# A change to a kernel

A Trainium2 kernel in Tile for eight cores. Each change is traced through the code before it is run; then its result is given, and at the end why.

## The inputs

From the reference program:

~~~python
D_MODEL = 1024
BATCH = 1
SEQ = 512
DEPTH = 1
RET_HEADS = 4
RET_QK_DIM = 128
RET_V_DIM = 256
RET_CHUNK = 128
RET_QK_WIDTH = RET_HEADS * RET_QK_DIM
RET_V_WIDTH = RET_HEADS * RET_V_DIM
ROPE_BASE = 10000.0
SGU_GROUPS = 4
SGU_GROUP_DIM = 256
SGU_CHUNK = 128
SGU_WIDTH = SGU_GROUPS * SGU_GROUP_DIM
IN_WIDTHS = (RET_QK_WIDTH, RET_QK_WIDTH, RET_V_WIDTH, RET_V_WIDTH, SGU_WIDTH, SGU_WIDTH, D_MODEL, D_MODEL)
IN_WIDTH = 7168
IN_SPLITS = (512, 1024, 2048, 3072, 4096, 5120, 6144)
PEER_HEADS = 8
PEER_N_KEYS = 128
PEER_N_EXPERTS = PEER_N_KEYS * PEER_N_KEYS
PEER_KEY_DIM = 256
PEER_HALF = PEER_KEY_DIM // 2
PEER_TOPK = 16
PEER_TOKEN_BLOCK = 128
N_MOD = 6
EPS = 1e-6
kernel_name = "hybrid_retention_sgu_peer_block"
_first_inputs = setup_float32
_narrow_inputs = setup_float32
~~~

The reference program's inputs, by name, type and shape, before any split over the cores:

~~~text
x: bfloat16 [1, 512, 1024]
c: bfloat16 [1, 1024]
w_ada: bfloat16 [1, 1024, 6144]
b_ada: bfloat16 [1, 6144]
norm1_g: bfloat16 [1, 1024]
w_in: bfloat16 [1, 1024, 7168]
ret_gn_g: bfloat16 [1, 1024]
sgu_ln_g: bfloat16 [1, 1024]
sgu_ln_b: bfloat16 [1, 1024]
sgu_w: bfloat16 [1, 4, 128, 128]
sgu_b: bfloat16 [1, 4, 128]
w_ret_out: bfloat16 [1, 1024, 1024]
w_sgu_out: bfloat16 [1, 1024, 1024]
w_out: bfloat16 [1, 1024, 1024]
norm2_g: bfloat16 [1, 1024]
peer_w_q: bfloat16 [1, 1024, 2048]
peer_sub_keys: bfloat16 [1, 8, 2, 128, 128]
peer_u: bfloat16 [1, 16384, 1024]
peer_v: bfloat16 [1, 16384, 1024]
final_g: bfloat16 [1024]
~~~

## The kernel

This version passes the check below.

~~~python
import math
import ml_dtypes
import numpy as np
import concourse.bass as bass
from concourse import mybir
F32 = mybir.dt.float32
BF = mybir.dt.bfloat16
U32 = mybir.dt.uint32
U16 = mybir.dt.uint16
AF = mybir.ActivationFunctionType
OP = mybir.AluOpType
AX = mybir.AxisListType
ALL = [list(range(8))]
EPS = 1e-6
NEG = -3.0e38
def input_shard_spec():
    e8 = ("core_a", "core_b", "hbm")
    e4 = ("core_a", "core_b")
    return {
        "ret_gn_g": (None, e8),
        "sgu_ln_g": (None, e8),
        "sgu_ln_b": (None, e8),
        "sgu_w": (None, e4, None, None),
        "sgu_b": (None, e4, None),
        "peer_w_q": (None, None, e8),
        "peer_sub_keys": (None, e8, None, None, None),
        "peer_u": (None, e8, None),
        "peer_v": (None, e8, None),
    }
def _tables():
    bf = ml_dtypes.bfloat16
    t = {}
    t["id_f"] = np.eye(128, dtype=np.float32)
    pos = np.arange(512, dtype=np.float32)
    inv = (10000.0 ** (-np.arange(64, dtype=np.float32) * 2.0 / 128)).astype(np.float32)
    ang = pos[:, None] * inv[None, :]
    cs = np.stack([np.cos(ang), np.sin(ang)], 1).astype(np.float32)
    t["rot"] = np.ascontiguousarray(cs.reshape(4, 128, 2, 64).transpose(1, 2, 0, 3))
    gam = 1.0 - 2.0 ** (-5.0 - np.arange(4, dtype=np.float64))
    j = np.arange(128)[:, None]
    t["tri"] = (np.arange(128)[None, :] >= j).astype(np.float32)
    gp = np.stack([gam[r // 2] ** (pos - 256) for r in range(8)])
    gt = np.stack([gp * 128 ** -0.5, 1.0 / gp], 1).reshape(8, 2, 4, 128)
    t["gam"] = np.ascontiguousarray(gt.transpose(0, 3, 1, 2).reshape(8, 128, 8)).astype(np.float32)
    t["cb"] = np.ascontiguousarray(np.stack(
        [np.eye(128), np.tril(np.ones((128, 128))), np.tile(np.arange(128.0)[None], (128, 1))], 1
    )).astype(np.float32).astype(bf)
    sel = np.zeros((128, 8, 128), np.float32)
    for R in range(8):
        for tt in range(16):
            for b in range(8):
                sel[R * 16 + tt, b, tt * 8 + b] = 1.0
    t["sel"] = sel.astype(bf)
    m = np.arange(128)
    t["same"] = (m[:, None] // 8 == m[None, :] // 8).astype(np.float32) / 1024.0
    t["blk"] = (np.arange(8)[:, None] == m[None, :] % 8).astype(np.float32)
    return t
GROUPS = [(0, 1, 16), (1, 2, 8), (2, 3, 5), (3, 4, 4), (4, 5, 3), (5, 8, 2), (8, 16, 1)]
NC_ = 50
def kernel(tc, ins, outs):
    nc = tc.nc
    V, S, T, P, D = nc.vector, nc.scalar, nc.tensor, nc.gpsimd, nc.sync
    out = outs[0]
    tabs = {k: nc.inline_tensor(v, name="tab_" + k) for k, v in _tables().items()}
    def tt(o, a, b, op, eng=None):
        return (eng or V).tensor_tensor(out=o, in0=a, in1=b, op=op)
    def ts(o, a, s1, s2, op0, op1=None, eng=None):
        if op1 is None:
            return (eng or V).tensor_scalar(out=o, in0=a, scalar1=s1, scalar2=None, op0=op0)
        return (eng or V).tensor_scalar(out=o, in0=a, scalar1=s1, scalar2=s2, op0=op0, op1=op1)
    def act(o, i, f, **kw):
        return S.activation(out=o, in_=i, func=f, **kw)
    def mm(o, l, r, start, stop):
        return T.matmul(o, l, r, start=start, stop=stop)
    def coll(o, i, pre=None, post=None, **kw):
        with tc.collective(replica_groups=ALL, shared_outs=[o], sems=1) as cc:
            (recv,) = cc.sems
            if pre:
                pre()
            inc = cc.remote_dma_broadcast_einops(o, i, remote_sem=recv, **kw)
            if post:
                post()
            cc.wait_inc(recv, inc, acquire=[o])
    with (
        tc.sbuf_pool(name="cst", bufs=1) as cp,
        tc.sbuf_pool(name="big", bufs=1) as bp,
        tc.psum_pool(name="ps", bufs=4) as pp,
        nc.allow_non_contiguous_dma(reason="small strided vectors"),
        tc.manual_schedule(engines=None),
    ):
        cur = {}
        def at(region, name, shape, dt):
            size = int(np.prod(shape[1:])) * mybir.dt.size(dt)
            size = (size + 31) // 32 * 32
            base, end = REG[region]
            off = cur.get(region, base)
            cur[region] = off + size
            assert off + size <= end, (region, name, off + size, end)
            return bp.tile(shape, dt, name=name, offset=off)
        K = 1024
        REG = {
            "ut": (0, 32 * K),
            "p1": (32 * K, 100 * K),
            "w3": (100 * K, 148 * K),
            "px": (32 * K, 50 * K),
            "v": (32 * K, 64 * K),
            "p4": (64 * K, 84 * K),
            "rx": (148 * K, 156 * K),
            "tk": (64 * K, 70 * K),
            "fc": (96 * K, 100 * K),
            "hA": (84 * K, 92 * K),
            "ql": (92 * K, 96 * K),
        }
        def ct(name, shape, dt):
            return cp.tile(shape, dt, name=name)
        def ps(shape, dt=F32, tag="ps", bufs=None, name="pst"):
            if tag in ("pg", "pu"):
                bufs = 2
            return pp.tile(shape, dt, name=name, tag=tag, bufs=bufs)
        cT = ct("cT", [128, 8], BF)
        D.dma_start(out=cT[:], in_=ins["c"][0].rearrange("(p k) -> p k", k=8))
        x = at("p1", "x", [128, 4, 1024], BF)
        xv = ins["x"][0].rearrange("(c p) d -> p c d", p=128)
        wada1 = at("p1", "wada1", [128, 8, 256], BF)
        wa = ins["w_ada"][0].rearrange("(p k) n -> p k n", k=8)
        cb = ct("cb", [128, 3, 128], BF)
        D.dma_start(out=x[:, 0, :], in_=xv[:, 0, :])
        D.dma_start(out=cb[:], in_=tabs["cb"][:, :, :])
        D.dma_start(out=x[:, 1, :], in_=xv[:, 1, :])
        idb, tril, iota = cb[:, 0, :], cb[:, 1, :], cb[:, 2, :]
        pid = D.partition_id()
        for z in range(2):
            D.dma_start(out=wada1[:, 4 * z:4 * z + 4], in_=wa[:, 4 * z:4 * z + 4, bass.ds(pid * 256, 256)])
        bada = ct("bada", [1, 768], BF)
        D.dma_start(out=bada[:, 0:256], in_=ins["b_ada"][:, bass.ds(pid * 256, 256)])
        D.dma_start(out=x[:, 2, :], in_=xv[:, 2, :])
        D.dma_start(out=x[:, 3, :], in_=xv[:, 3, :])
        grow = ct("grow", [16, 128], BF)
        for z, key in enumerate(("norm1_g", "norm2_g")):
            D.dma_start(out=grow[8 * z:8 * z + 8, :], in_=ins[key][0].rearrange("(k p) -> k p", p=128))
        junk = at("p1", "junk", [128, 2, 1024], BF)
        diag = at("p1", "diag", [128, 4, 2, 128], BF)
        w1 = at("p1", "w1", [128, 8, 512], BF)
        wi = ins["w_in"][0].rearrange("(k p) n -> p k n", p=128)
        hd = pid // 2
        def load_w1(s, off):
            D.dma_start(out=w1[:, :, s * 128:(s + 1) * 128], in_=wi[:, :, bass.ds(off, 128)])
        load_w1(0, pid * 128 + 4096)
        tri = ct("tri", [128, 128], F32)
        gmt = ct("gmt", [128, 2, 4], F32)
        gng = ct("gng", [128, 1], BF)
        lng = ct("lng", [128, 128], BF)
        lnb = ct("lnb", [128, 128], BF)
        ws = ct("ws", [128, 128], BF)
        bs = ct("bs", [1, 128], BF)
        D.dma_start(out=lng[:], in_=ins["sgu_ln_g"][:, :].to_broadcast([128, 128]))
        D.dma_start(out=lnb[:], in_=ins["sgu_ln_b"][:, :].to_broadcast([128, 128]))
        D.dma_start(out=tri[:], in_=tabs["tri"][:, :])
        rot = at("p1", "rot", [128, 2, 4, 64], F32)
        w2 = at("p1", "w2", [128, 8, 512], BF)
        xl = ct("xl", [64, 1024], BF)
        wada2 = at("p1", "wada2", [128, 8, 384], BF)
        wada3 = ct("wada3", [128, 8, 128], BF)
        def loads_p1():
            load_w1(1, pid * 128 + 1024)
            D.dma_start(out=gng[:], in_=ins["ret_gn_g"].rearrange("o p -> p o"))
            load_w1(2, hd * 128)
            D.dma_start(out=gmt[:].rearrange("p a i -> p (a i)"), in_=tabs["gam"][bass.ds(pid, 1)].rearrange("o p n -> (o p) n"))
            load_w1(3, hd * 128 + 512)
            D.dma_start(out=rot[:], in_=tabs["rot"][:, :, :, :])
            D.dma_start(out=bs[:], in_=ins["sgu_b"][0])
            D.dma_start(out=w2[:, :, 0:128], in_=wi[:, :, bass.ds(pid * 128 + 3072, 128)])
            D.dma_start(out=bada[:, 256:640], in_=ins["b_ada"][:, bass.ds(pid * 384 + 2048, 384)])
            for z in range(2):
                D.dma_start(out=w2[:, 4 * z:4 * z + 4, 256:512], in_=wi[:, 4 * z:4 * z + 4, bass.ds(pid * 256 + 5120, 256)])
            D.dma_start(out=bada[:, 640:768], in_=ins["b_ada"][:, bass.ds(pid * 128 + 5120, 128)])
            D.dma_start(out=w2[:, :, 128:256], in_=wi[:, :, bass.ds(pid * 128 + 2048, 128)])
            D.dma_start(out=ws[:], in_=ins["sgu_w"][0, 0])
            for z in range(4):
                D.dma_start(out=wada2[:, 2 * z:2 * z + 2], in_=wa[:, 2 * z:2 * z + 2, bass.ds(pid * 384 + 2048, 384)])
            load_w("wsg", "w_sgu_out", 1)
        w3 = {}
        for nm, key in (("wsg", "w_sgu_out"), ("wr", "w_ret_out"), ("wo", "w_out")):
            w3[nm] = at("w3", nm, [128, 8, 1024], BF)
        wsg, wr, wo = w3["wsg"], w3["wr"], w3["wo"]
        UT = at("ut", "UT", [128, 16, 8, 128], BF)
        upv = ins["peer_u"][0].rearrange("(t p) (k d) -> p t k d", p=128, k=8)
        vpv = ins["peer_v"][0].rearrange("(t p) d -> p t d", p=128)
        ukeys = ct("ukeys", [128, 2, 128], BF)
        wq = ct("wq", [128, 8, 256], BF)
        idf = ct("idf", [128, 128], F32)
        sel = ct("sel", [128, 8, 128], BF)
        same = ct("same", [128, 128], F32)
        blk = ct("blk", [8, 128], F32)
        fgr = ct("fgr", [8, 128], BF)
        def load_w(nm, key, parts, ks=range(8)):
            src = ins[key][0].rearrange("(k p) n -> p k n", p=128)
            h = 128 // parts
            for k in ks:
                for z in range(parts):
                    D.dma_start(out=w3[nm][z * h:z * h + h, k, :], in_=src[z * h:z * h + h, k, :])
        def loads_w3():
            load_w("wr", "w_ret_out", 1, range(5))
            D.dma_start(out=xl[:], in_=ins["x"][0][bass.ds(pid * 64, 64), :])
        def loads_u():
            load_w("wo", "w_out", 1)
            D.dma_start(out=wq[:], in_=ins["peer_w_q"][0].rearrange("(k p) n -> p k n", p=128))
            D.dma_start(out=ukeys[:], in_=ins["peer_sub_keys"][0, 0].rearrange("h n c -> n h c"))
            D.dma_start(out=idf[:], in_=tabs["id_f"][:, :])
            D.dma_start(out=blk[:], in_=tabs["blk"][:, :])
            D.dma_start(out=fgr[:], in_=ins["final_g"].rearrange("(b n) -> b n", n=128))
            for t in range(6):
                D.dma_start(out=UT[:, t], in_=upv[:, t])
        def loads_v(Vt):
            for t in range(6, 12):
                D.dma_start(out=UT[:, t], in_=upv[:, t])
            D.dma_start(out=wada3[:], in_=wa[:, :, bass.ds(pid * 128 + 5120, 128)])
            for t in range(12, 16):
                D.dma_start(out=UT[:, t], in_=upv[:, t])
            for t in range(16):
                D.dma_start(out=Vt[:, t, :], in_=vpv[:, t, :])
            D.dma_start(out=sel[:], in_=tabs["sel"][:, :, :])
            D.dma_start(out=same[:], in_=tabs["same"][:, :])
        ut_next = [0]
        def u_tiles(n, engs, both=False):
            for z in range(n):
                t = ut_next[0]
                if t >= 16:
                    return
                ut_next[0] += 1
                pu = ps([128, 8, 128], BF, tag="pg" if both and t % 2 else "pu", name="put")
                for k in range(8):
                    T.transpose(pu[:, k, :], UT[:, t, k, :], idb)
                if engs[z % len(engs)] is V:
                    V.tensor_copy(UT[:, t], pu[:])
                else:
                    act(UT[:, t], pu[:], AF.Copy)
        epst = ct("epst", [128, 1], F32)
        V.memset(epst[:], EPS)
        onesb = ct("onesb", [128, 128], BF)
        V.memset(onesb[:], 1.0)
        o256 = ct("o256", [128, 128], BF)
        V.memset(o256[:], 1.0 / 256)
        o1024 = ct("o1024", [128, 128], BF)
        V.memset(o1024[:], 1.0 / 1024)
        wsrc = ct("wsrc", [128, 512], BF)
        V.memset(wsrc[:], 0.0)
        def warm(n):
            pd = ps([128, 512], name="pd")
            for _ in range(n):
                mm(pd[:], wsrc[:, 0:128], wsrc[:], True, True)
        def rsqrt_newton(dst, src, sh, name):
            xx = ct(name + "_x", sh, F32)
            y = ct(name + "_y", sh, F32)
            a = ct(name + "_a", sh, F32)
            ts(xx[:], src, EPS, None, OP.add)
            yield
            ts(y[:].bitcast(U32), xx[:].bitcast(U32), 1, None, OP.logical_shift_right)
            yield
            ts(y[:].bitcast(U32), y[:].bitcast(U32), -1.0, float(0x5F3759DF), OP.mult, OP.add)
            yield
            for it in range(2):
                tt(a[:], xx[:], y[:], OP.mult)
                yield
                V.scalar_tensor_tensor(out=a[:], in0=a[:], scalar=-0.5, in1=y[:], op0=OP.mult, op1=OP.mult)
                yield
                V.scalar_tensor_tensor(out=(dst if it == 1 else y[:]), in0=a[:], scalar=1.5, in1=y[:],
                                       op0=OP.add, op1=OP.mult)
                yield
        def run(*gens):
            gens = list(gens)
            while gens:
                for g in list(gens):
                    if next(g, "end") == "end":
                        gens.remove(g)
        def lnexp_table():
            return S.preload_act_table_set("natural_log_exp_and_others")
        def lnexp(dst, src, bias, scale=1.0):
            act(dst, src, AF.Ln, bias=bias, scale=scale)
            act(dst, dst, AF.Exp, scale=-0.5)
        lnexp_table()
        csg = ct("csg", [128, 8], F32)
        act(csg[:], cT[:], AF.Exp, scale=-1.0)
        ca = ct("ca", [128, 8], F32)
        ts(csg[:], csg[:], 1.0, None, OP.add)
        V.reciprocal(out=csg[:], in_=csg[:])
        tt(ca[:], csg[:], cT[:], OP.mult)
        chl = ct("chl", [128, 8, 2], BF)
        V.tensor_copy(chl[:, :, 0], ca[:])
        tt(chl[:, :, 1], ca[:], chl[:, :, 0], OP.subtract)
        one0 = ct("one0", [1, 2], BF)
        V.memset(one0[:], 0.0)
        V.memset(one0[:, 0:1], 1.0)
        def mod_part(w, nb, boff, name, tag="ps"):
            pm = ps([128, nb, 2], name="pm" + name, tag=tag)
            for b in range(nb):
                for k in range(8):
                    mm(pm[:, b, :], w[:, k, b * 128:(b + 1) * 128], chl[:, k, :], k == 0, False)
                mm(pm[:, b, :], bada[:, boff + b * 128:boff + (b + 1) * 128], one0[:], False, True)
            return pm
        warm(9)
        ssq = ct("ssq", [128, 2, 4], F32)
        rst = ct("rst", [128, 4], F32)
        ngT = ct("ngT", [128, 16], F32)
        mine1 = ct("mine1", [128, 2], F32)
        hT = at("p1", "hT", [128, 8, 512], BF)
        allm = ct("allm", [128, 8, 2], F32)
        m1 = allm[:].rearrange("p r f -> p (r f)")
        s1 = m1[:, 0:8]
        a1 = ct("a1", [128, 8], F32)
        pxs = {}
        def row_sq(i):
            act(junk[:, 0, 0:512], x[:, i, 0:512], AF.Square, accum_out=ssq[:, 0, i:i + 1])
            V.scalar_tensor_tensor(out=junk[:, 1, 0:512], in0=x[:, i, 512:1024], scalar=1.0 / 1024, in1=x[:, i, 512:1024],
                                   op0=OP.mult, op1=OP.mult, accum_out=ssq[:, 1, i:i + 1])
        tot = ct("tot", [128, 4], F32)
        def row_rst(i):
            V.scalar_tensor_tensor(out=tot[:, i:i + 1], in0=ssq[:, 0, i:i + 1], scalar=1.0 / 1024, in1=ssq[:, 1, i:i + 1],
                                   op0=OP.mult, op1=OP.add)
            lnexp(rst[:, i:i + 1], tot[:, i:i + 1], epst[:])
        def row_diag(i):
            ts(diag[:, i, 0, :], idb, rst[:, i:i + 1], None, OP.mult)
            V.scalar_tensor_tensor(out=diag[:, i, 1, :], in0=idb, scalar=rst[:, i:i + 1], in1=diag[:, i, 0, :],
                                   op0=OP.mult, op1=OP.subtract)
        def x_chunk(i):
            h = i // 2
            if i % 2 == 0:
                for kp in range(4):
                    tag = "ps" if h == 0 else ("pg" if kp < 2 else "pu")
                    pxs[h, kp] = ps([128, 2, 256], name="px%d" % (4 * h + kp), tag=tag)
            o = 128 * (i % 2)
            for k in range(8):
                for z in range(2):
                    mm(pxs[h, k // 2][:, k % 2, o:o + 128], x[:, i, k * 128:(k + 1) * 128], diag[:, i, z, :],
                       z == 0, z == 1)
        def h_half(h):
            for k in range(8):
                o, i_ = hT[:, k, 256 * h:256 * h + 256], pxs[h, k // 2][:, k % 2, :]
                if k // 2 % 2 == 0:
                    act(o, i_, AF.Identity, scale=a1[:, k:k + 1], bias=s1[:, k:k + 1])
                else:
                    ts(o, i_, a1[:, k:k + 1], s1[:, k:k + 1], OP.mult, OP.add)
        row_sq(0)
        row_rst(0)
        row_sq(1)
        row_diag(0)
        row_rst(1)
        row_diag(1)
        x_chunk(0)
        row_sq(2)
        pm1 = mod_part(wada1, 2, 0, "1", tag="pu")
        V.tensor_reduce(out=mine1[:], in_=pm1[:], axis=AX.X, op=OP.add)
        coll(allm[:], mine1[:], pre=lambda: P.tensor_copy(w1[0:1, 0, 128:130], mine1[0:1, :]), repeat="R p f -> S p R f")
        loads_p1()
        x_chunk(1)
        row_rst(2)
        row_sq(3)
        row_diag(2)
        row_rst(3)
        row_diag(3)
        pgr = ps([128, 16], BF, name="pgr", tag="pu")
        T.transpose(pgr[:], grow[:], cb[0:16, 0, 0:16])
        V.tensor_copy(ngT[:], pgr[:])
        x_chunk(2)
        x_chunk(3)
        V.scalar_tensor_tensor(out=a1[:], in0=m1[:, 8:16], scalar=1.0, in1=ngT[:, 0:8], op0=OP.add, op1=OP.mult)
        h_half(0)
        h_half(1)
        gsv = at("p1", "gsv", [128, 4, 128], F32)
        stm = ct("stm", [128, 24], F32)
        st = stm[:].rearrange("p (a b) -> p a b", a=4)
        vb = at("p1", "vb", [128, 4, 128], BF)
        ra = at("p1", "ra", [128, 2, 2, 2, 64], F32)
        rb = at("p1", "rb", [128, 2, 2, 2, 64], F32)
        qk = at("p1", "qk", [128, 4, 2, 2, 64], BF)
        qs = at("p1", "qs", [128, 2, 256], F32)
        stA = ct("stA", [128, 8, 24], F32)
        for i in range(4):
            pj = ps([128, 256], name="pj")
            for k in range(8):
                mm(pj[:], hT[:, k, i * 128:(i + 1) * 128], w1[:, k, 0:256], k == 0, k == 7)
            act(gsv[:, i, :], pj[:, 0:128], AF.Gelu)
            act(vb[:, i, :], pj[:, 128:256], AF.Copy)
            V.bn_stats(out=st[:, i, :], in_=gsv[:, i, :])
        coll(stA[:], stm[:], repeat="R p f -> S p R f")
        loads_w3()
        for i in range(4):
            pj = ps([128, 256], name="pj")
            for k in range(8):
                mm(pj[:], hT[:, k, i * 128:(i + 1) * 128], w1[:, k, 256:512], k == 0, k == 7)
            z = i % 2
            for a in range(2):
                act(qs[:, z, a * 128:a * 128 + 128], pj[:, a * 128:a * 128 + 128], AF.Copy, scale=gmt[:, a, i:i + 1])
            pq = qs[:, z].rearrange("p (a h f) -> p (a h) f", a=2, h=2)
            for (dst, c) in ((ra, 0), (rb, 1)):
                tt(dst[:, z].rearrange("p a h f -> p (a h) f"), pq,
                   rot[:, c, i, :].unsqueeze(1).to_broadcast([128, 4, 64]), OP.mult)
            tt(qk[:, i, :, 0, :], ra[:, z, :, 0, :], rb[:, z, :, 1, :], OP.subtract)
            tt(qk[:, i, :, 1, :], ra[:, z, :, 1, :], rb[:, z, :, 0, :], OP.add)
        def colproj(off, name):
            pj = ps([128, 512], name=name)
            for k in range(8):
                mm(pj[:], w2[:, k, off:off + 128], hT[:, k, :], k == 0, k == 7)
            return pj
        gu = at("p1", "gu", [128, 512], F32)
        pu_ = colproj(0, "pu_")
        act(gu[:], pu_[:], AF.Gelu)
        qkT = at("p1", "qkT", [128, 2, 512], BF)
        pt = ps([128, 2, 512], BF, name="pt", tag="pg")
        for a in (1, 0):
            for i in range(4):
                T.transpose(pt[:, a, i * 128:(i + 1) * 128],
                            qk[:, i, a].rearrange("p h f -> p (h f)"), idb)
            V.tensor_copy(qkT[:, a, :], pt[:, a, :])
        sg = at("px", "sg", [128, 512], F32)
        gxa = at("px", "gxa", [128, 8, 2, 64], BF)
        gxb = at("px", "gxb", [128, 8, 3, 64], BF)
        def s8(ap):
            return ap.rearrange("p (s t) -> p s t", s=8)
        def gate_proj(b):
            pgt = colproj(256 + b * 128, "pgt")
            act(gxb[:, :, 1 + b, :], s8(pgt[:]), AF.Sigmoid)
        gate_proj(0)
        wsm = ct("wsm", [128, 128], BF)
        tt(wsm[:], ws[:], tril, OP.mult)
        mv = ct("mv", [128, 4, 2], F32)
        rs = ct("rs", [128, 4], F32)
        vn = at("px", "vn", [128, 4, 128], F32)
        vnb = at("px", "vnb", [128, 4, 128], BF)
        for i in range(4):
            V.bn_aggr(out=mv[:, i, :], in_=stA[:, :, i * 6:(i + 1) * 6])
        newton = rsqrt_newton(rs[:], mv[:, :, 1], [128, 4], "rns")
        for i in range(4):
            next(newton, None)
            V.scalar_tensor_tensor(out=vn[:, i, :], in0=gsv[:, i, :], scalar=mv[:, i, 0:1], in1=lng[:],
                                   op0=OP.subtract, op1=OP.mult)
        AT = at("px", "AT", [128, 4, 512], BF)
        pas = []
        for j in range(4):
            n = 512 - 128 * j
            pa = ps([128, 512], name="pa", tag="pg" if j % 2 == 0 else "pu")
            mm(pa[:, 0:n], qkT[:, 1, j * 128:(j + 1) * 128], qkT[:, 0, j * 128:512], True, True)
            pas.append(pa)
        pw = ps([128, 128], BF, name="pw")
        wsT = ct("wsT", [128, 128], BF)
        T.transpose(pw[:], wsm[:], idb)
        for j in range(4):
            n = 512 - 128 * j
            next(newton, None)
            tt(AT[:, j, 0:128], pas[j][:, 0:128], tri[:], OP.mult)
            if j < 3:
                act(AT[:, j, 128:n], pas[j][:, 128:n], AF.Copy)
        V.tensor_copy(wsT[:], pw[:])
        run(newton)
        for i in range(4):
            V.scalar_tensor_tensor(out=vnb[:, i, :], in0=vn[:, i, :], scalar=rs[:, i:i + 1], in1=lnb[:],
                                   op0=OP.mult, op1=OP.add)
        pg = colproj(128, "pg")
        py = ps([128, 512], name="py")
        for j in range(4):
            n = 512 - 128 * j
            mm(py[:, j * 128:512], vb[:, j, :], AT[:, j, 0:n], j == 0, j == 3)
        act(sg[:], pg[:], AF.Sigmoid)
        act(gxa[:, :, 1, :], s8(py[:]), AF.Copy)
        pz = ps([128, 512], name="pz")
        for i in range(4):
            mm(pz[:, i * 128:(i + 1) * 128], vnb[:, i, :], wsT[:], True, False)
            mm(pz[:, i * 128:(i + 1) * 128], onesb[0:1, :], bs[:], False, True)
        tt(gxa[:, :, 0, :], s8(pz[:]), s8(gu[:]), OP.mult)
        V.scalar_tensor_tensor(out=gxb[:, :, 0, :], in0=s8(pg[:]), scalar=gng[:, 0:1], in1=s8(sg[:]),
                               op0=OP.mult, op1=OP.mult)
        GrA = at("rx", "GrA", [128, 8, 2, 64], BF)
        GrB = at("rx", "GrB", [128, 8, 3, 64], BF)
        m2c = ct("m2c", [128, 8, 3], F32)
        with tc.collective(replica_groups=ALL, shared_outs=[GrA[:], GrB[:], m2c[:]], sems=3) as cc:
            P.tensor_copy(wr[0:1, 5, 0:2], gxa[0:1, 0, :, 0])
            load_w("wr", "w_ret_out", 1, range(5, 8))
            inc_a = cc.remote_dma_broadcast_einops(
                GrA[:].rearrange("p r a t -> p r (a t)"), gxa[:].rearrange("p s a t -> p s (a t)"),
                remote_sem=cc.sems[0], rearrange="R p S f -> S p R f")
            cc.wait_inc(cc.sems[0], inc_a, acquire=[GrA[:]])
            gate_proj(1)
            lnexp_table()
            pm2 = mod_part(wada2, 3, 256, "2")
            mine2 = ct("mine2", [128, 3], F32)
            V.tensor_reduce(out=mine2[:], in_=pm2[:], axis=AX.X, op=OP.add)
            P.tensor_copy(wo[0:1, 0, 0:3], gxb[0:1, 0, :, 0])
            loads_u()
            inc_b = cc.remote_dma_broadcast_einops(
                GrB[:].rearrange("p r a t -> p r (a t)"), gxb[:].rearrange("p s a t -> p s (a t)"),
                remote_sem=cc.sems[1], rearrange="R p S f -> S p R f")
            inc_m = cc.remote_dma_broadcast_einops(m2c[:], mine2[:], remote_sem=cc.sems[2], repeat="R p f -> S p R f")
            cc.wait_inc(cc.sems[1], inc_b, acquire=[GrB[:]])
            cc.wait_inc(cc.sems[2], inc_m, acquire=[m2c[:]])
        m2 = m2c[:].rearrange("p r f -> p (r f)")
        g1, s2 = m2[:, 0:8], m2[:, 8:16]
        a2 = ct("a2", [128, 8], F32)
        Zr = GrA[:, :, 0, :]
        Yr = GrA[:, :, 1, :]
        pxl = ps([128, 8, 64], BF, name="pxl", tag="pu")
        for k in range(8):
            T.transpose(pxl[:, k, :], xl[:, k * 128:(k + 1) * 128], cb[0:64, 0, 0:64])
        xlT = ct("xlT", [128, 8, 64], F32)
        def w8(name, dt=F32):
            return at("p4", name, [128, 8, 64], dt)
        def b64(ap):
            return ap.unsqueeze(2).to_broadcast([128, 8, 64])
        def local_mm(w, rhs, name, z):
            po = ps([128, 4, 64], name=name)
            for n in range(4):
                for k in range(8):
                    mm(po[:, n, :], w[:, k, (4 * z + n) * 128:(4 * z + n + 1) * 128], rhs[:, k, :], k == 0, k == 7)
            return po
        def gated(dst, po, r0):
            tt(dst.rearrange("p (r a) t -> p r a t", a=2), po[:].rearrange("p (r a) t -> p r a t", a=2),
               GrB[:, r0:r0 + 2, 1:3, :], OP.mult)
        pmu = ps([128, 4, 64], name="pmu", tag="pg")
        Yv = Yr.rearrange("p (h z) t -> p h z t", z=2)
        for z in range(2):
            mm(pmu[:], o256[:], Yv[:, :, z, :], z == 0, z == 1)
        yc = w8("yc")
        ycv = yc[:].rearrange("p (h z) t -> p h z t", z=2)
        for z in range(2):
            tt(ycv[:, :, z, :], Yv[:, :, z, :], pmu[:], OP.subtract)
        ysq = w8("ysq", BF)
        act(ysq[:], yc[:], AF.Square)
        pB = [local_mm(wsg, Zr, "pB", 0)]
        pvr = ps([128, 4, 64], name="pvr", tag="pg")
        ysv = ysq[:].rearrange("p (h z) t -> p h z t", z=2)
        for z in range(2):
            mm(pvr[:], o256[:], ysv[:, :, z, :], z == 0, z == 1)
        pB.append(local_mm(wsg, Zr, "pB", 1))
        rv = ct("rv", [128, 4, 64], F32)
        lnexp(rv[:], pvr[:], epst[:])
        zg = w8("zg")
        V.tensor_copy(xlT[:], pxl[:])
        tt(zg[:], yc[:], GrB[:, :, 0, :], OP.mult)
        za = w8("za", BF)
        zav = za[:].rearrange("p (h z) t -> p h z t", z=2)
        zgv = zg[:].rearrange("p (h z) t -> p h z t", z=2)
        for z in range(2):
            tt(zav[:, :, z, :], zgv[:, :, z, :], rv[:], OP.mult)
        t1 = w8("t1")
        t2 = w8("t2")
        mg = w8("mg", BF)
        hv = (slice(0, 4), slice(4, 8))
        for z in range(2):
            gated(t2[:, hv[z]], pB[z], 4 + 2 * z)
        for z in range(2):
            gated(t1[:, hv[z]], local_mm(wr, za, "pA", z), 2 * z)
            tt(mg[:, hv[z]], t1[:, hv[z]], t2[:, hv[z]], OP.add)
        x1 = ct("x1", [128, 8, 64], F32)
        xsq = w8("xsq", BF)
        h2 = w8("h2")
        pn = ps([128, 64], name="pn", tag="pu")
        V.scalar_tensor_tensor(out=a2[:], in0=m2[:, 16:24], scalar=1.0, in1=ngT[:, 8:16], op0=OP.add, op1=OP.mult)
        pO = [ps([128, 4, 64], name="pO") for z in range(2)]
        for k in range(8):
            for n in range(8):
                mm(pO[n // 4][:, n % 4, :], wo[:, k, n * 128:(n + 1) * 128], mg[:, k, :], k == 0 and n % 4 == 0, k == 7 and n % 4 == 3)
        for z in range(2):
            tt(x1[:, hv[z]], pO[z][:], g1[:, hv[z]].unsqueeze(2).to_broadcast([128, 4, 64]), OP.mult)
        for z in range(2):
            tt(x1[:, hv[z]], x1[:, hv[z]], xlT[:, hv[z]], OP.add)
            act(xsq[:, hv[z]], x1[:, hv[z]], AF.Square)
        for z in range(2):
            tt(h2[:, hv[z]], x1[:, hv[z]], a2[:, hv[z]].unsqueeze(2).to_broadcast([128, 4, 64]), OP.mult)
        for k in range(8):
            mm(pn[:], o1024[:], xsq[:, k, :], k == 0, k == 7)
        r2 = ct("r2", [128, 64], F32)
        lnexp(r2[:], pn[:], epst[:])
        h2b = [ct("h2b%d" % z, [128, 4, 64], BF) for z in range(2)]
        for z in range(2):
            tt(h2[:, hv[z]], h2[:, hv[z]], r2[:].unsqueeze(1).to_broadcast([128, 4, 64]), OP.mult)
            tt(h2b[z][:], h2[:, hv[z]], s2[:, hv[z]].unsqueeze(2).to_broadcast([128, 4, 64]), OP.add)
        hA = [at("hA", "hA%d" % z, [128, 8, 256], BF) for z in range(2)]
        with tc.collective(replica_groups=ALL, shared_outs=[hA[0][:], hA[1][:]], sems=2) as cc:
            incs = [cc.remote_dma_broadcast_einops(hA[z][:], h2b[z][:].rearrange("p k t -> p (k t)"),
                                                   remote_sem=cc.sems[z], repeat="R p f -> S p R f")
                    for z in range(2)]
            P.tensor_copy(UT[0:1, 6, 0, 0:4], h2b[1][0:1, 0, 0:4])
            for z in range(2):
                cc.wait_inc(cc.sems[z], incs[z], acquire=[hA[z][:]])
        hAk = [hA[k // 4][:].rearrange("p r (k t) -> p r k t", k=4)[:, :, k % 4, :] for k in range(8)]
        pk = ps([128, 2, 128], BF, name="pk")
        for h in range(2):
            T.transpose(pk[:, h, :], ukeys[:, h, :], idb)
        keyT = ct("keyT", [128, 2, 128], BF)
        V.tensor_copy(keyT[:], pk[:])
        x1p = bp.tile([128, 64, 8], F32, name="x1p", offset=156 * K)
        x1q = at("fc", "x1q", [128, 4, 128], F32)
        g2c = ct("g2c", [128, 8], F32)
        gf = ct("gf", [8, 2, 128], F32)
        gfb = at("fc", "gfb", [128, 2, 128], F32)
        def const_a():
            px1 = ps([128, 4, 128], name="px1")
            for p in range(4):
                T.transpose(px1[:, p, :], x1p[:, 16 * p:16 * p + 16, :].rearrange("p t k -> p (t k)"), idf[:])
            act(x1q[:], px1[:], AF.Copy)
        def const_b():
            pm3 = mod_part(wada3, 1, 640, "3")
            mine3 = ct("mine3", [128, 1], F32)
            V.tensor_reduce(out=mine3[:], in_=pm3[:], axis=AX.X, op=OP.add)
            coll(g2c[:], mine3[:], repeat="R p f -> S p (R f)")
        def const_c():
            pgt2 = ps([8, 128], name="pgt2", tag="pu")
            T.transpose(pgt2[:], g2c[:], idf[:])
            V.tensor_copy(gf[:, 0], pgt2[:])
            V.tensor_copy(gf[:, 1], fgr[:])
        def const_d():
            pbl = ps([128, 2, 128], name="pbl", tag="pu")
            mm(pbl[:], blk[:], gf[:], True, True)
            V.tensor_copy(gfb[:], pbl[:])
        u_tiles(5, [S, V], True)
        qhl = []
        pqs = [ps([128, 512], name="pqq") for h in range(2)]
        for kz in range(2):
            for h in range(2):
                for k in range(4 * kz, 4 * kz + 4):
                    mm(pqs[h][:].rearrange("p (r t) -> p r t", r=8), wq[:, k, h * 128:(h + 1) * 128], hAk[k],
                       k == 0, k == 7)
        for h in range(2):
            qh = at("ql", "qh%d" % h, [128, 512], BF)
            ql = at("ql", "ql%d" % h, [128, 512], BF)
            act(qh[:], pqs[h][:], AF.Copy)
            tt(ql[:], pqs[h][:], qh[:], OP.subtract)
            qhl.append((qh, ql))
        psc = []
        u_tiles(1, [S])
        def scores(h):
            qh, ql = qhl[h]
            sc = ps([128, 4, 128], name="sc", tag="pg")
            for i in range(4):
                mm(sc[:, i, :], qh[:, i * 128:(i + 1) * 128], keyT[:, h, :], True, False)
                mm(sc[:, i, :], ql[:, i * 128:(i + 1) * 128], keyT[:, h, :], False, True)
            psc.append(sc)
        Vt = at("v", "Vt", [128, 16, 1024], BF)
        loads_v(Vt)
        A = bp.tile([128, 16, 512], BF, name="A", offset=100 * K)
        Av = A[:].rearrange("p e (r t) -> p e r t", r=8)
        def s_tile(e):
            pse = ps([128, 512], name="pse")
            for k in range(8):
                mm(pse[:].rearrange("p (r t) -> p r t", r=8), UT[:, e, k, :], hAk[k], k == 0, k == 7)
            act(A[:, e, :], pse[:], AF.Gelu)
        iotaT = bp.tile([128, 128, 16], BF, name="iotaT", offset=76 * K)
        P.tensor_copy(iotaT[:], iota.unsqueeze(2).to_broadcast([128, 128, 16]))
        P.tensor_copy(x1p[:], x1[:].rearrange("p k t -> p t k"))
        scores(0)
        s_tile(0)
        u_tiles(2, [S])
        scores(1)
        V8 = ct("V8", [128, 2, 4, 16], F32)
        I8 = ct("I8", [128, 2, 4, 16], U32)
        Kf = ct("Kf", [128, 2, 4, 16], F32)
        w_tk = [ct("tkw%d" % z, [128, 128], F32) for z in range(2)]
        def top16i(h, i):
            s_ = psc[h][:, i, :]
            w_ = w_tk[i % 2]
            V.max(out=V8[:, h, i, 0:8], in_=s_)
            yield
            V.max_index(out=I8[:, h, i, 0:8], in_max=V8[:, h, i, 0:8], in_values=s_)
            yield
            V.match_replace(out=w_[:], in_to_replace=V8[:, h, i, 0:8], in_values=s_, imm_value=NEG)
            yield
            V.max(out=V8[:, h, i, 8:16], in_=w_[:])
            yield
            V.max_index(out=I8[:, h, i, 8:16], in_max=V8[:, h, i, 8:16], in_values=w_[:])
            yield
        for h in range(2):
            for i in (0, 2):
                run(top16i(h, i), top16i(h, i + 1))
            ts(Kf[:, h], I8[:, h], float(128 * 256 if h == 0 else 256), None, OP.mult)
        cand = at("tk", "cand", [128, 4, NC_], F32)
        ecand = at("tk", "ecand", [128, 4, NC_], F32)
        off = 0
        for (i0, i1, n) in GROUPS:
            ni = i1 - i0
            for (dst, src, eng) in ((cand, V8, V), (ecand, Kf, P)):
                o = dst[:, :, off:off + ni * n].rearrange("p a (i j) -> p a i j", j=n)
                i_ = src[:, 0, :, i0:i1].unsqueeze(3).to_broadcast([128, 4, ni, n])
                j_ = src[:, 1, :, 0:n].unsqueeze(2).to_broadcast([128, 4, ni, n])
                tt(o, i_, j_, OP.add, eng)
            off += ni * n
        t16 = ct("t16", [128, 4, 16], F32)
        cw = ct("cw", [128, 2, 64], F32)
        def top16(dst, src, z):
            V.max(out=dst[:, 0:8], in_=src)
            yield
            V.match_replace(out=cw[:, z, 0:NC_], in_to_replace=dst[:, 0:8], in_values=src, imm_value=NEG)
            yield
            V.max(out=dst[:, 8:16], in_=cw[:, z, 0:NC_])
            yield
        for i in (0, 2):
            run(top16(t16[:, i, :], cand[:, i, :], 0), top16(t16[:, i + 1, :], cand[:, i + 1, :], 1))
        for e in range(1, 4):
            s_tile(e)
            u_tiles(2 if e < 3 else 1, [S])
        cm = at("tk", "cm", [128, 4, NC_], F32)
        tt(cm[:], cand[:], t16[:, :, 0:1].to_broadcast([128, 4, NC_]), OP.subtract)
        msk = at("tk", "msk", [128, 4, NC_], F32)
        tt(msk[:], cand[:], t16[:, :, 15:16].to_broadcast([128, 4, NC_]), OP.is_ge)
        ex = at("tk", "ex", [128, 4, NC_], F32)
        act(ex[:], cm[:], AF.Exp)
        em = at("tk", "em", [128, 4, NC_], F32)
        tt(em[:], ecand[:], msk[:], OP.mult, P)
        tt(ex[:], ex[:], msk[:], OP.mult)
        Z = ct("Z", [128, 4], F32)
        V.tensor_reduce(out=Z[:], in_=ex[:], axis=AX.X, op=OP.add)
        V.reciprocal(out=Z[:], in_=Z[:])
        wb = at("tk", "wb", [128, 4, NC_], BF)
        tt(wb[:], ex[:], Z[:].unsqueeze(2).to_broadcast([128, 4, NC_]), OP.mult)
        wbits = at("tk", "wbits", [128, 2, 4, NC_], U16)
        ts(wbits[:, 0], wb[:].bitcast(U16), 8, None, OP.logical_shift_right)
        ts(wbits[:, 1], wb[:].bitcast(U16), 255, None, OP.bitwise_and)
        pay = ct("pay", [128, 2, 4, NC_], F32)
        PB = ct("PB", [128, 2, 4, 16], F32)
        for z in range(2):
            tt(pay[:, z], em[:], wbits[:, z], OP.add)
            for i in (0, 2):
                run(top16(PB[:, z, i, :], pay[:, z, i, :], 0), top16(PB[:, z, i + 1, :], pay[:, z, i + 1, :], 1))
        for e in range(4, 7):
            s_tile(e)
            if e == 4:
                const_b()
            u_tiles(1, [S])
        pTs = [ps([16, 512], name="pT%d" % z, tag="pu") for z in range(2)]
        pS = bp.tile([16, 2, 512], F32, name="pS", offset=144 * K)
        for z in range(2):
            for i in range(4):
                T.transpose(pTs[z][:, i * 128:(i + 1) * 128], PB[:, z, i, :], idf[:])
            V.tensor_copy(pS[:, z, :], pTs[z][:])
            if z == 0:
                s_tile(7)
        pR = ct("pR", [128, 2, 64], F32)
        coll(pR[:], pS[:], rearrange="R r a (S t) -> S (R r) a t")
        for e in range(8, 11):
            s_tile(e)
            if e == 8:
                const_a()
        pI = ct("pI", [128, 2, 64], U32)
        V.tensor_copy(pI[:], pR[:])
        k12 = ct("k12", [128, 2, 64], U32)
        ts(k12[:, 0], pI[:, 0], 15, None, OP.logical_shift_right)
        ts(k12[:, 1], pI[:, 0], 8, 127, OP.logical_shift_right, OP.bitwise_and)
        kf = ct("kf", [128, 2, 64], BF)
        V.tensor_copy(kf[:], k12[:])
        wi_ = ct("wi_", [128, 2, 64], U32)
        ts(wi_[:, 0], pI[:, 0], 255, 24, OP.bitwise_and, OP.logical_shift_left)
        ts(wi_[:, 1], pI[:, 1], 255, 16, OP.bitwise_and, OP.logical_shift_left)
        wt = ct("wt", [128, 64], F32)
        tt(wt[:].bitcast(U32), wi_[:, 0], wi_[:, 1], OP.bitwise_or)
        wtb = ct("wtb", [128, 64], BF)
        V.tensor_copy(wtb[:], wt[:])
        Gqs = []
        def bvt(ap):
            return ap.unsqueeze(1).to_broadcast([128, 128, 16])
        def g_piece(p):
            t0 = p * 16
            o1 = bp.tile([128, 128, 16], BF, name="o1_%d" % p, offset=(148 if p % 2 == 0 else 80) * K)
            o2 = bp.tile([128, 128, 16], BF, name="o2_%d" % p, offset=(152 if p % 2 == 0 else 92) * K)
            tt(o2[:], iotaT[:], bvt(kf[:, 1, t0:t0 + 16]), OP.is_equal)
            tt(o1[:], iotaT[:], bvt(kf[:, 0, t0:t0 + 16]), OP.is_equal)
            tt(o1[:], o1[:], bvt(wtb[:, t0:t0 + 16]), OP.mult)
            Gs = bp.tile([128, 8, 16, 16], BF, name="Gs%d" % p, offset=(116 + 4 * p) * K)
            for q in range(4):
                pG = ps([128, 4, 128], name="pG", tag="pg" if q % 2 == 0 else "pu")
                for u in range(4):
                    mm(pG[:, u, :], o2[:, :, q * 4 + u], o1[:, :, q * 4 + u], True, True)
                act(Gs[:, :, :, q * 4:q * 4 + 4].rearrange("p s k t -> p t (s k)"), pG[:], AF.Copy)
            Gq = bp.tile([128, 8, 16, 16], BF, name="Gq%d" % p, offset=(132 + 4 * p) * K)
            coll(Gq[:].rearrange("p r k t -> p r (k t)"), Gs[:].rearrange("p s k t -> p s (k t)"),
                 rearrange="R p S f -> S p R f")
            Gqs.append(Gq)
        g_piece(0)
        s_tile(11)
        g_piece(1)
        s_tile(12)
        s_tile(13)
        g_piece(2)
        s_tile(14)
        g_piece(3)
        s_tile(15)
        lnexp_table()
        outv = out[0].rearrange("(r q t) (b n) -> q (t b) r n", r=8, q=4, n=128)
        Cps, Ors, x2s, fos, frs = [], [], [], [], {}
        def c_piece(p):
            Cp = bp.tile([128, 16, 8, 16], BF, name="Cp%d" % p, offset=(4 * p if p else 70) * K)
            for z in range(2):
                ez = slice(8 * z, 8 * z + 8)
                tt(Cp[:, ez], Av[:, ez, :, p * 16:p * 16 + 16],
                   Gqs[p][:, :, ez, :].rearrange("p r k t -> p k r t"), OP.mult)
            Cps.append(Cp)
        def v_piece(p, hooks):
            po = [ps([128, 512], name="po%d" % z) for z in range(2)]
            for e in range(16):
                for z in range(2):
                    mm(po[z][:], Cps[p][:, e].rearrange("p r t -> p (r t)"), Vt[:, e, z * 512:(z + 1) * 512],
                       e == 0, e == 15)
                if e in hooks:
                    hooks[e]()
            Os = bp.tile([128, 1024], BF, name="Os%d" % p, offset=(24 + 2 * p) * K)
            act(Os[:, 0:512], po[0][:], AF.Copy)
            V.tensor_copy(Os[:, 512:1024], po[1][:])
            Or = bp.tile([128, 1024], BF, name="Or%d" % p, offset=(84 + 2 * p) * K)
            coll(Or[:], Os[:], rearrange="R (S p) n -> S (R p) n")
            Ors.append([Or[:, b * 128:(b + 1) * 128] for b in range(8)])
        def v_last(p, hooks):
            Ors.append([])
            cols = [(0, 512), (512, 256), (768, 256)]
            pos = []
            OsA = bp.tile([128, 768], BF, name="OlA", offset=(24 + 2 * p) * K)
            OrA = bp.tile([128, 768], BF, name="OrlA", offset=(84 + 2 * p) * K)
            OsB = ct("OlB", [128, 256], BF)
            OrB = ct("OrlB", [128, 256], BF)
            def send_a():
                act(OsA[:, 512:768], pos[1][:], AF.Copy)
                coll(OrA[:], OsA[:], rearrange="R (S p) n -> S (R p) n")
                Ors[p] += [OrA[:, b * 128:(b + 1) * 128] for b in range(6)]
            for z, (c0, n) in enumerate(cols):
                po = ps([128, n], name="po%d" % z)
                for e in range(16):
                    mm(po[:], Cps[p][:, e].rearrange("p r t -> p (r t)"), Vt[:, e, c0:c0 + n], e == 0, e == 15)
                    if (z, e) in hooks:
                        hooks[z, e]()
                    if (z, e) == (1, 1):
                        V.tensor_copy(OsA[:, 0:512], pos[0][:])
                    if (z, e) == (2, 1):
                        send_a()
                pos.append(po)
            act(OsB[:], pos[2][:], AF.Copy)
            fr = frs[p - 1]
            coll(OrB[:], OsB[:], post=lambda: P.tensor_copy(fr[0:1, 0, 0:1], fr[0:1, 0, 0:1]),
                 rearrange="R (S p) n -> S (R p) n")
            D.dma_start(out=outv[p - 1], in_=fr[:])
            Ors[p] += [OrB[:, b * 128:(b + 1) * 128] for b in range(2)]
        def f_sum(p):
            Or = Ors[p]
            pf = ps([128, 128], name="pf", tag="pu")
            for b in range(8):
                mm(pf[:], sel[:, b, :], Or[b], b == 0, b == 7)
            x2 = ct("x2_%d" % p, [128, 128], F32)
            tt(x2[:], pf[:], gfb[:, 0, :], OP.mult)
            tt(x2[:], x2[:], x1q[:, p, :], OP.add)
            sj = cp.tile([128, 128], F32, name="sj", bufs=1)
            sa = ct("sa%d" % p, [128, 1], F32)
            V.scalar_tensor_tensor(out=sj[:], in0=x2[:], scalar=1.0, in1=x2[:], op0=OP.mult, op1=OP.mult,
                                   accum_out=sa[:])
            x2s.append((x2, sa))
        def f_out(p):
            fr = bp.tile([128, 8, 128], BF, name="fr%d" % p, offset=(16 + 2 * p) * K)
            coll(fr[:], fos[p][:], repeat="R p f -> S p R f")
            frs[p] = fr
            if p != 2:
                D.dma_start(out=outv[p], in_=fr[:])
        def f_norm(p, send=True):
            x2, sa = x2s[p]
            pss = ps([128, 1], name="pss", tag="pg")
            mm(pss[:], same[:], sa[:], True, True)
            rr = ct("rr%d" % p, [128, 1], F32)
            lnexp(rr[:], pss[:], epst[:])
            fo = ct("fo%d" % p, [128, 128], BF)
            V.scalar_tensor_tensor(out=fo[:], in0=x2[:], scalar=rr[:, 0:1], in1=gfb[:, 1, :],
                                   op0=OP.mult, op1=OP.mult)
            fos.append(fo)
            if send:
                f_out(p)
        c_piece(0)
        c_piece(1)
        for p in range(4):
            hooks = {}
            if p:
                hooks = {5: lambda q=p - 1: f_sum(q), 8: lambda q=p - 1: f_norm(q)}
            if p == 0:
                hooks = {3: lambda: c_piece(2), 6: lambda: c_piece(3), 9: const_c, 12: const_d}
            if p < 3:
                v_piece(p, hooks)
        v_last(3, {(0, 10): lambda: f_sum(2), (0, 14): lambda: f_norm(2)})
        f_sum(3)
        f_norm(3)
~~~

## The check

Each version is built for the chip and then run in the instruction-level simulator with its race detector on. The run must end, and the outputs must be finite and agree with the reference within bounds. A version can fail by a data race, a semaphore race, a deadlock, NaN or inf, wrong values, a read of memory that it has not written, or a refusal by the build. The simulator fills memory that was never written with NaN and refuses most reads of bytes that still belong to an earlier tile. Tile gives a tile its slot at its first write; tiles of one tag take their slots in the order in which the code first writes them, while other ready work may be reordered; a deadlock over slots is found when the kernel is built. The race detector takes semaphore waits and drains, with what follows from them, as order. Queue order serves between TensorE's matmuls and transposes, except in the row-tile case below; on another engine it does not order a compute instruction's write after an earlier compute instruction's read, whatever the distance. It also counts as data races, when nothing orders them, two engines on one PSUM bank and 32-partition quadrant, reads included; two matmuls from different row tiles of one tiling mode into one bank and quadrant; and two Pool instructions in which different Q7 cores both read or both write the same 16 partitions, the cores being counted from each operand's start partition. A wait on an engine's compute instruction covers its earlier compute instructions. Most reads of SBUF or PSUM bytes last written under another tensor's name are refused, padding included.

## Change 1, to the kernel above

~~~diff
--- before.py
+++ after.py
@@ -127,13 +127,13 @@
         D.dma_start(out=x[:, 0, :], in_=xv[:, 0, :])
         D.dma_start(out=cb[:], in_=tabs["cb"][:, :, :])
         D.dma_start(out=x[:, 1, :], in_=xv[:, 1, :])
+        D.dma_start(out=x[:, 2, :], in_=xv[:, 2, :])
         idb, tril, iota = cb[:, 0, :], cb[:, 1, :], cb[:, 2, :]
         pid = D.partition_id()
         for z in range(2):
             D.dma_start(out=wada1[:, 4 * z:4 * z + 4], in_=wa[:, 4 * z:4 * z + 4, bass.ds(pid * 256, 256)])
         bada = ct("bada", [1, 768], BF)
         D.dma_start(out=bada[:, 0:256], in_=ins["b_ada"][:, bass.ds(pid * 256, 256)])
-        D.dma_start(out=x[:, 2, :], in_=xv[:, 2, :])
         D.dma_start(out=x[:, 3, :], in_=xv[:, 3, :])
         grow = ct("grow", [16, 128], BF)
         for z, key in enumerate(("norm1_g", "norm2_g")):
@@ -200,19 +200,22 @@
                 for z in range(parts):
                     D.dma_start(out=w3[nm][z * h:z * h + h, k, :], in_=src[z * h:z * h + h, k, :])
         def loads_w3():
-            load_w("wr", "w_ret_out", 1, range(5))
+            load_w("wr", "w_ret_out", 1, range(6))
             D.dma_start(out=xl[:], in_=ins["x"][0][bass.ds(pid * 64, 64), :])
         def loads_u():
-            load_w("wo", "w_out", 1)
+            for z in range(2):
+                for k in range(0, 8, 2):
+                    D.dma_start(out=wo[:, k:k + 2, 512 * z:512 * z + 512],
+                                in_=ins["w_out"][0].rearrange("(k p) n -> p k n", p=128)[:, k:k + 2, 512 * z:512 * z + 512])
             D.dma_start(out=wq[:], in_=ins["peer_w_q"][0].rearrange("(k p) n -> p k n", p=128))
             D.dma_start(out=ukeys[:], in_=ins["peer_sub_keys"][0, 0].rearrange("h n c -> n h c"))
             D.dma_start(out=idf[:], in_=tabs["id_f"][:, :])
             D.dma_start(out=blk[:], in_=tabs["blk"][:, :])
             D.dma_start(out=fgr[:], in_=ins["final_g"].rearrange("(b n) -> b n", n=128))
-            for t in range(6):
+            for t in range(4):
                 D.dma_start(out=UT[:, t], in_=upv[:, t])
         def loads_v(Vt):
-            for t in range(6, 12):
+            for t in range(4, 12):
                 D.dma_start(out=UT[:, t], in_=upv[:, t])
             D.dma_start(out=wada3[:], in_=wa[:, :, bass.ds(pid * 128 + 5120, 128)])
             for t in range(12, 16):
@@ -473,8 +476,8 @@
         GrB = at("rx", "GrB", [128, 8, 3, 64], BF)
         m2c = ct("m2c", [128, 8, 3], F32)
         with tc.collective(replica_groups=ALL, shared_outs=[GrA[:], GrB[:], m2c[:]], sems=3) as cc:
-            P.tensor_copy(wr[0:1, 5, 0:2], gxa[0:1, 0, :, 0])
-            load_w("wr", "w_ret_out", 1, range(5, 8))
+            P.tensor_copy(wr[0:1, 6, 0:2], gxa[0:1, 0, :, 0])
+            load_w("wr", "w_ret_out", 1, range(6, 8))
             inc_a = cc.remote_dma_broadcast_einops(
                 GrA[:].rearrange("p r a t -> p r (a t)"), gxa[:].rearrange("p s a t -> p s (a t)"),
                 remote_sem=cc.sems[0], rearrange="R p S f -> S p R f")
@@ -555,15 +558,15 @@
         pn = ps([128, 64], name="pn", tag="pu")
         V.scalar_tensor_tensor(out=a2[:], in0=m2[:, 16:24], scalar=1.0, in1=ngT[:, 8:16], op0=OP.add, op1=OP.mult)
         pO = [ps([128, 4, 64], name="pO") for z in range(2)]
-        for k in range(8):
-            for n in range(8):
-                mm(pO[n // 4][:, n % 4, :], wo[:, k, n * 128:(n + 1) * 128], mg[:, k, :], k == 0 and n % 4 == 0, k == 7 and n % 4 == 3)
+        for z in range(2):
+            for k in range(8):
+                for n in range(4):
+                    mm(pO[z][:, n, :], wo[:, k, (4 * z + n) * 128:(4 * z + n + 1) * 128], mg[:, k, :],
+                       k == 0 and n == 0, k == 7 and n == 3)
         for z in range(2):
             tt(x1[:, hv[z]], pO[z][:], g1[:, hv[z]].unsqueeze(2).to_broadcast([128, 4, 64]), OP.mult)
-        for z in range(2):
             tt(x1[:, hv[z]], x1[:, hv[z]], xlT[:, hv[z]], OP.add)
             act(xsq[:, hv[z]], x1[:, hv[z]], AF.Square)
-        for z in range(2):
             tt(h2[:, hv[z]], x1[:, hv[z]], a2[:, hv[z]].unsqueeze(2).to_broadcast([128, 4, 64]), OP.mult)
         for k in range(8):
             mm(pn[:], o1024[:], xsq[:, k, :], k == 0, k == 7)
@@ -578,7 +581,7 @@
             incs = [cc.remote_dma_broadcast_einops(hA[z][:], h2b[z][:].rearrange("p k t -> p (k t)"),
                                                    remote_sem=cc.sems[z], repeat="R p f -> S p R f")
                     for z in range(2)]
-            P.tensor_copy(UT[0:1, 6, 0, 0:4], h2b[1][0:1, 0, 0:4])
+            P.tensor_copy(UT[0:1, 4, 0, 0:4], h2b[1][0:1, 0, 0:4])
             for z in range(2):
                 cc.wait_inc(cc.sems[z], incs[z], acquire=[hA[z][:]])
         hAk = [hA[k // 4][:].rearrange("p r (k t) -> p r k t", k=4)[:, :, k % 4, :] for k in range(8)]
@@ -611,7 +614,7 @@
             pbl = ps([128, 2, 128], name="pbl", tag="pu")
             mm(pbl[:], blk[:], gf[:], True, True)
             V.tensor_copy(gfb[:], pbl[:])
-        u_tiles(5, [S, V], True)
+        u_tiles(4, [S, V], True)
         qhl = []
         pqs = [ps([128, 512], name="pqq") for h in range(2)]
         for kz in range(2):
@@ -626,7 +629,7 @@
             tt(ql[:], pqs[h][:], qh[:], OP.subtract)
             qhl.append((qh, ql))
         psc = []
-        u_tiles(1, [S])
+        u_tiles(2, [S])
         def scores(h):
             qh, ql = qhl[h]
             sc = ps([128, 4, 128], name="sc", tag="pg")
~~~

### Trace

**Step 1, the hunks in order.**
- x load: the DMA of `x[:, 2, :]` moves ahead of the `wada1` and `bada` loads on the sync queue.
- `loads_w3`: `wr` rows k = 0..5 instead of 0..4.
- `loads_u`: `wo` arrives as eight DMAs of [128, 2, 512] instead of eight of [128, 1024]; the `UT` loop covers t = 0..3 instead of 0..5.
- `loads_v`: the first `UT` loop covers t = 4..11 instead of 6..11.
- GrA/GrB collective: the Pool marker goes to `wr[0:1, 6, 0:2]`, and the rest of `wr` is k = 6, 7.
- pO: the loops become z, k, n, with start at k == 0 and n == 0; the three residual loops merge into one loop over z.
- hA collective: the Pool marker moves from `UT[0:1, 6, 0, 0:4]` to `UT[0:1, 4, 0, 0:4]`.
- `u_tiles(5, [S, V], True)` becomes 4, and the later `u_tiles(1, [S])` becomes 2.

**Step 2, the x load.** Does anything read `x[:, 2]` before its DMA? Its first reader is `row_sq(2)`, far below both positions. The destination is 2 KiB per partition of tile `x`, in the same form as its neighbours. Only the issue position changes, and Tile derives the semaphore from the write.

**Step 3, wr.** Are all eight rows written once? `range(6)` gives k = 0..5, and `range(6, 8)` gives 6 and 7. The marker `P.tensor_copy(wr[0:1, 6, 0:2], gxa[0:1, 0, :, 0])` writes two elements of row 6, which the DMA of k = 6 then overwrites; that is a tracked write after write on overlapping bytes. The first reader is `local_mm(wr, za, "pA", z)`, after all of them. Row 5 carries no marker now and is loaded whole in `loads_w3`. Rows complete.

**Step 4, wo.** Do the halves cover the tile? For z = 0, k = 0, 2, 4, 6 fill columns 0..511 of rows k and k+1; z = 1 fills columns 512..1023. That is 2 x 4 x (2 x 512) = 8192 elements per partition, which equals 8 x 1024. Source and destination are both [128, 2, 512] with a contiguous last dimension, and dim 0 steps partitions. The marker `wo[0:1, 0, 0:3]` falls in the first DMA (z = 0, k = 0) and is overwritten. The readers are the pO matmuls, later in the code.

**Step 5, pO accumulation.** Does one start flag per bank still serve? `pO[0]` and `pO[1]` are separate tiles, [128, 256] float32 = 1 KiB each, in separate banks of tag "ps". For z = 0, k = 0, n = 0 start is set, which clears the written bits of the whole 2 KiB bank on all four quadrants. For n = 1..3 at k = 0 the bits of those columns are clear, so the matmul overwrites; at k = 1..7 it adds. This is the `first_mm` rule of the Trainium skill's page "PSUM — Partial Sum Buffer": start on the first matmul only, with groups on disjoint columns. Nothing else starts a group in that bank, and stop falls on the last matmul, k = 7, n = 3. For z = 1 the weight columns are (4 + n) x 128, which matches the old n = 4..7. The values are unchanged.

**Step 6, merged residual loop.** For z = 0: x1 = pO·g1, x1 += xlT, xsq by ScalarE, h2 = x1·a2, all on k 0..3; z = 1 does the same on 4..7. `a2` is computed above and `xlT` earlier. Each half depends only on its own half, and the pn matmuls read all of xsq afterwards. No read moves ahead of its write.

**Step 7, UT: who writes tile t before its transpose?** `u_tiles` takes `t = ut_next[0]`, increments it, and reads `UT[:, t, k, :]` through `T.transpose(pu[:, k, :], UT[:, t, k, :], idb)` for k = 0..7. It then writes the result back in place with `act(UT[:, t], pu[:], AF.Copy)` or a VectorE copy.
- `loads_u` writes t = 0, 1, 2, 3 only.
- `u_tiles(4, [S, V], True)` takes t = 0, 1, 2, 3; each is loaded.
- `u_tiles(2, [S])`, just after `psc = []`, takes t = 4 and then t = 5.
- Only after that come `Vt = at("v", ...)` and `loads_v(Vt)`, whose loop `for t in range(4, 12)` issues the DMAs of t = 4 and 5.

The old counts were 5 + 1 = 6 transposed before `loads_v`, with six tiles loaded. The new counts are 4 + 2 = 6 transposed, with four loaded. The two sums no longer agree.

**Step 8, could anything else have filled UT[:, 4] and UT[:, 5]?** `UT` lies at "ut", bytes 0..32K of the pool, 2 KiB per t, so t = 4 and 5 hold bytes 8K..12K. No other region starts below 32K. The later tiles that reuse these bytes (`Cp1`, at 4K..8K, `Cp2` at 8K..12K, and the rest) are written much later. The one earlier write is the marker `UT[0:1, 4, 0, 0:4]`: four elements of partition 0. All else in t = 4, and the whole of t = 5, is unwritten at the transpose.

Could the scheduler put the DMA first? The read precedes the write in the trace, so the tracked edge is a write after a read: the DMA of t = 4 must follow the transposes and the copy back. No schedule repairs it.

**Step 9, what follows if the run went on.** The transposes would carry NaN fill into the bank and back into `UT`; the DMAs of `loads_v` would then lay raw, untransposed rows over t = 4 and 5. `ut_next` is already 6, so those tiles are never transposed, and `s_tile(4)` and `s_tile(5)` would multiply by wrong weights. The finite error comes only after the transposes have read those tiles.

**Step 10, remaining place.** The marker at t = 4 is before `loads_v` and inside its first DMA, so it gates as intended. Later `u_tiles` calls start at t = 6 as before, loaded by `loads_v`.

**Step 11, forecast.** The wr, wo, pO and residual changes hold. The fault on every schedule is the transpose of `UT[:, 4]` and `UT[:, 5]` before anything has loaded them: a read of never-written memory. Ranked behind it are the NaN it would carry and the wrong values from untransposed tiles. The build has no printed reason to stop, since `UT` as a tile already has its slot. The expected first failure is the unwritten read in the simulator.

Verdict before the run: it reads memory that it has not written, or goes out of bounds (chance of passing: 2 in 100).

### Result

The version produced NaN or inf.

~~~text
concourse.bass_interp.WorkerFailure: Worker process crashed during simulation: 1 (exit code 1), 2 (exit code 1), 3 (exit code 1), 4 (exit code 1), 5 (exit code 1), 6 (exit code 1), 7 (exit code 1), 8 (exit code 1)
Worker 1 raised bass_rust.NonfiniteError: put_1033 has 131068 nan elements, 99.9969482421875%
(The other workers' errors are in this exception's `raised`, and on stderr.)
~~~

## Trying a fix

Step 7 found it: `put` holds 128 x 1024 = 131072 elements, and the 131068 NaN in put_1033 leave the marker's four values in `UT[:, 4]`. Tiles 4 and 5 need transposing after `loads_v`; moving `u_tiles` there keeps the four-tile early load. No other slip.

~~~diff
--- before.py
+++ after.py
@@ -630,5 +630,4 @@
             qhl.append((qh, ql))
         psc = []
-        u_tiles(2, [S])
         def scores(h):
             qh, ql = qhl[h]
@@ -652,5 +651,5 @@
         scores(0)
         s_tile(0)
-        u_tiles(2, [S])
+        u_tiles(4, [S])
         scores(1)
         V8 = ct("V8", [128, 2, 4, 16], F32)
~~~

Tiles 4 to 7 are now transposed after their DMAs are traced, so the tracked write precedes the read. The counts run 4, 8, 10, 12, 13, 14, 15, 16, and every `s_tile(e)` still follows the transpose of its tile. The longer run rotates the two "pu" buffers, each released by its ScalarE copy. The remaining risk is a fault in the wr, wo or pO hunks hidden by the early stop, and their arithmetic holds. Chance of passing: 92 in 100.

The patched version passed the check.

The run confirms that transposing tiles 4 to 7 after `loads_v(Vt)` passes the check; the patched version was not run on a chip. This cures the fault. It gives up the early transposes of tiles 4 and 5, which now stand after `s_tile(0)` and ahead of `scores(1)`. Directly after `loads_v(Vt)` was another place. The wr, wo and pO hunks passed only together with the rest.

## Why change 1 failed

The deciding rule, from the check's text, is that the simulator fills never-written memory with NaN; that a transpose must follow its load comes from the code. In the original kernel `for t in range(6)` in `loads_u` protected the same six transposes.

A chip would be harmed too (not run), as the code settles: stale bytes would be transposed, and tiles 4 and 5 would then be left with untransposed weights.

The trace in hindsight. The forecast was right about the fault, though not about how it is reported. Step 7 decided it by counting four loaded tiles against six transposed.

Step 11 is false in "The expected first failure is the unwritten read in the simulator": the simulator reported NaN values and no separate refusal of an unwritten read.

Step 8 is false in "The later tiles that reuse these bytes (`Cp1`, at 4K..8K": tiles 4 and 5 hold 8K..12K, which `Cp1` ends before; `Cp2` is the one there.

The count in the message confirms step 8's reading that the four marker elements were all that tile 4 held. The second fault, untransposed tiles 4 and 5 (step 9), is absent from the patched version, since the transposes there follow the loads.

To carry over. When a change shifts tiles from an early load loop to a later one, recount the tiles consumed before the later loop is called against those the early loop loads, and do not count a few-element marker write as a load.
